# A change to a kernel

A Trainium2 kernel in raw Bass for eight cores. Each change is traced through the code before it is run; then its result is given, and at the end why.

## The inputs

From the reference program:

~~~python
D_MODEL = 1024
BATCH = 1
SEQ = 1024
DEPTH = 1
CHUNK = 64
EPS = 1e-6
A_WIDTH = 512
CONV_WIDTH_A = 3
N_HEADS = 8
N_KV_HEADS = 2
HEAD_DIM = 64
WINDOW = 128
WINDOW_CHUNKS = WINDOW // CHUNK
SGU_LEN = 128
SGU_GROUPS = 4
SGU_WIDTH = 512
SGU_GROUP_DIM = SGU_WIDTH // SGU_GROUPS
N_BRANCH = 3
BRANCH_WIDTH = 512
D_FF = 2816
CONV_WIDTH_F = 3
SPLIT_SIZES = (A_WIDTH, A_WIDTH, A_WIDTH,
               N_HEADS * HEAD_DIM, N_KV_HEADS * HEAD_DIM, N_KV_HEADS * HEAD_DIM,
               SGU_WIDTH, SGU_WIDTH,
               N_BRANCH * D_MODEL)
D_IN = sum(SPLIT_SIZES)
SPLIT_POINTS = [int(c) for c in np.cumsum(SPLIT_SIZES)[:-1]]
kernel_name = 'hybrid_gated_conv_swa_sgu_convffn'
_drawn_inputs = setup_inputs
def setup_inputs(seed: int = 0) -> dict:
    key = jax.random.key(seed)
    ks = jax.random.split(key, 17)
    f32 = jnp.float32
    nrm = lambda k, shape, scale: jax.random.normal(k, shape, f32) * scale
    return {
        'x': nrm(ks[0], (BATCH, SEQ, D_MODEL), 1.0),
        'mix_norm_g': 1.0 + nrm(ks[1], (DEPTH, D_MODEL), 0.02),
        'w_in': nrm(ks[2], (DEPTH, D_MODEL, D_IN), D_MODEL ** -0.5),
        'b_in': nrm(ks[3], (DEPTH, D_IN), 0.02),
        'conv_a_w': nrm(ks[4], (DEPTH, CONV_WIDTH_A, A_WIDTH), CONV_WIDTH_A ** -0.5),
        'q_norm_g': 1.0 + nrm(ks[5], (DEPTH, HEAD_DIM), 0.02),
        'k_norm_g': 1.0 + nrm(ks[6], (DEPTH, HEAD_DIM), 0.02),
        'attn_sink': nrm(ks[7], (DEPTH, N_HEADS), 0.5),
        'sgu_norm_g': 1.0 + nrm(ks[8], (DEPTH, SGU_WIDTH), 0.02),
        'sgu_w': nrm(ks[9], (DEPTH, SGU_GROUPS, SGU_LEN, SGU_LEN), SGU_LEN ** -0.5),
        'sgu_b': 1.0 + nrm(ks[10], (DEPTH, SGU_GROUPS, SGU_LEN), 0.02),
        'w_branch': nrm(ks[11], (DEPTH, N_BRANCH, BRANCH_WIDTH, D_MODEL), BRANCH_WIDTH ** -0.5),
        'w_out': nrm(ks[12], (DEPTH, D_MODEL, D_MODEL), D_MODEL ** -0.5),
        'ffn_norm_g': 1.0 + nrm(ks[13], (DEPTH, D_MODEL), 0.02),
        'w_up': nrm(ks[14], (DEPTH, D_MODEL, 2 * D_FF), D_MODEL ** -0.5),
        'conv_f_w': nrm(ks[15], (DEPTH, CONV_WIDTH_F, 2 * D_FF), CONV_WIDTH_F ** -0.5),
        'w_down': nrm(ks[16], (DEPTH, D_FF, D_MODEL), D_FF ** -0.5),
    }
def setup_inputs(seed=0):
    import zlib
    import numpy as np
    out = dict(_drawn_inputs(seed))
    spreads = {}
    factors = {'q_norm_g': 8.0,
     'k_norm_g': 8.0,
     'attn_sink': 8.0,
     'sgu_norm_g': 8.0,
     'sgu_b': 8.0,
     'ffn_norm_g': 4.257}
    for name, (base, spread) in spreads.items():
        noise = np.random.default_rng([zlib.crc32(name.encode()), seed]).standard_normal(out[name].shape)
        drawn = base * np.exp(spread * noise) if base else spread * noise
        out[name] = __import__('jax').numpy.asarray(drawn.astype(out[name].dtype))
    for name, factor in factors.items():
        out[name] = (out[name] * factor).astype(out[name].dtype)
    return out
~~~

## The kernel

This version passes the check below.

~~~python
from contextlib import ExitStack
import concourse.bass as bass
from concourse import mybir
F32 = mybir.dt.float32
F32R = mybir.dt.float32r
ALU = mybir.AluOpType
ACT = mybir.ActivationFunctionType
AX_X = mybir.AxisListType.X
CORES = 8
P = 128
SEQ = 1024
D = 1024
KD = D // P
BR = 512
KB = BR // P
OWN = SEQ // CORES
FRAME = 2 * OWN
HALO = 2
W = HALO + OWN
WA = 2 * HALO + OWN
T2 = FRAME - W
HD = 64
CHUNK = 64
SG = 4
SVV = BR + P
FF_TILES = 22
EPS = 1e-6
TILES = 10
BLOCK = KD * P
RING = 8
SPLIT = 3
DOWN_LAG = 2
C_MIX, C_FFN, C_BIAS = 0, 8, 16
N_BIAS = 45
C_CONVF = C_BIAS + N_BIAS
C_CONVA = C_CONVF + 2 * FF_TILES * 3
C_QG = C_CONVA + KB * 3
C_KG, C_SGU, C_SINK, C_MASK = C_QG + 1, C_QG + 2, C_QG + 6, C_QG + 16
C_HEADS = C_QG + 17
C_IDENT = C_HEADS + P
N_CONST = C_IDENT + P
Z_K, Z_Q, Z_U, Z_A, Z_GA, Z_GC, Z_GB, Z_OUT, Z_UP = 0, 1, 5, 9, 21, 37, 53, 69, 77
Z_END = Z_UP + 2 * FF_TILES
BIAS_OF = {Z_K: 0, Z_Q: 1, Z_U: 5, Z_GC: 9, Z_A: 17, Z_GA: 29, Z_GB: 37}
ACT_READS = list(range(Z_U, Z_A)) + list(range(Z_A, Z_GA, 3)) + list(range(Z_GA, Z_OUT, 2))
DVE_READS = [z for z in range(Z_END) if z not in ACT_READS]
DOWN_UNITS = FF_TILES // 2
SVV_UNITS = 3
STREAM = [("kq", i) for i in range(3)] + [("u", i) for i in range(2)] + [("a", i) for i in range(6)]
STREAM += [("svv", i) for i in range(SVV_UNITS)]
for _stage in ("ga", "gc", "gb"):
    STREAM += [(_stage, i) for i in range(KD)]
STREAM += [("out", i) for i in range(KD // 2)]
for _r in range(FF_TILES):
    STREAM += [("up", _r)]
    if _r % 2 == 0:
        STREAM += [("down", _r // 2)]
POOL_SPLITS = [0]
UNIT = {name: n for n, name in enumerate(STREAM)}
def unit_of(z):
    for z0, stage in ((Z_UP, "up"), (Z_OUT, "out"), (Z_GB, "gb"), (Z_GC, "gc"), (Z_GA, "ga"), (Z_A, "a"), (Z_U, "u"),
                      (Z_K, "kq")):
        if z >= z0:
            return UNIT[stage, (z - z0) // 2], (z - z0) % 2 * BLOCK
LAST_Z = {unit_of(z)[0]: z for z in range(Z_END)}
class Count:
    def __init__(self):
        self.n = 0
    def up(self):
        self.n += 1
        return self.n
def hybrid_layer(nc, x, w_kq, w_svv, w_u, w_gc, w_a, w_ga, w_gb, w_out, w_up, w_down, const, rows, sgu_wt,
                 alibi, out):
    with ExitStack() as ctx:
        def sb(name, shape, dt=F32):
            return ctx.enter_context(nc.sbuf_tensor(name, shape, dt))
        def sem(name):
            return ctx.enter_context(nc.semaphore(name))
        ring = sb("ring", [P, RING, 2 * BLOCK])
        split_hi = sb("split_hi", [P, SPLIT * 2 * BLOCK], F32R)
        split_lo = sb("split_lo", [P, SPLIT * 2 * BLOCK], F32R)
        const_sb = sb("const_sb", [P, N_CONST])
        rows_sb = sb("rows_sb", [P, SVV + SG * W])
        sgu_wt_sb = sb("sgu_wt_sb", [P, SG, P])
        ones = sb("ones", [P, P])
        eps = sb("eps", [P, 1])
        power = sb("power", [P, 1])
        xt = sb("xt", [P, KD, FRAME])
        rms_x = sb("rms_x", [P, FRAME])
        rs_x = sb("rs_x", [P, FRAME])
        h = sb("h", [P, KD, FRAME])
        k_own = sb("k_own", [P, 2, FRAME])
        q_main = sb("q_main", [P, 2, 4, CHUNK])
        q_halo = sb("q_halo", [P, P])
        q_scale = sb("q_scale", [P, 1])
        sv = sb("sv", [P, 2, SVV])
        sumsq = sb("sumsq", [P, 2])
        meansq = sb("meansq", [P, 2])
        rs_sv = sb("rs_sv", [P, 2])
        v_mid = sb("v_mid", [P, P])
        u = sb("u", [P, SG, W])
        sgu = sb("sgu", [P, SG, W])
        y_c = sb("y_c", [P, KB, W])
        peak = sb("peak", [P, TILES])
        sink_e = sb("sink_e", [P, TILES])
        denom = sb("denom", [P, TILES])
        y_b = sb("y_b", [P, KB, W])
        y_a = sb("y_a", [P, KB, W])
        merged = sb("merged", [P, KD, W])
        x1 = sb("x1", [P, KD, W])
        rms_x1 = sb("rms_x1", [P, W])
        rs_x1 = sb("rs_x1", [P, W])
        parts_hi = sb("parts_hi", [P, FF_TILES * OWN], F32R)
        parts_lo = sb("parts_lo", [P, FF_TILES * OWN], F32R)
        h_hi = parts_hi[:, 0:KD * FRAME].rearrange("p (k t) -> p k t", k=KD)
        h_lo = parts_lo[:, 0:KD * FRAME].rearrange("p (k t) -> p k t", k=KD)
        act_hi = parts_hi[:, :].rearrange("p (k t) -> p k t", k=FF_TILES)
        act_lo = parts_lo[:, :].rearrange("p (k t) -> p k t", k=FF_TILES)
        probs = sb("probs", [P, TILES * P])
        x1_sq = h[:, :, 0:W]
        xg = ring[:, RING - 1, :].rearrange("p (k t) -> p k t", k=KD)
        a_c, a_ch = (t[:, :, :].rearrange("p k t -> p (k t)")[:, 0:KB * WA].rearrange("p (j t) -> p j t", j=KB)
                     for t in (merged, x1))
        scratch = sb("scratch", [P, 4 * FRAME + 4 * 4 * W])
        place = [0]
        def short(n):
            place[0] += n
            assert place[0] <= scratch.shape[1]
            return scratch[:, place[0] - n:place[0]]
        x_sq = short(KD * FRAME).rearrange("p (k t) -> p k t", k=KD)
        place[0] = 0
        k_raw, k_sq, rms_k, rs_k = (short(FRAME) for _ in range(4))
        q_raw, q_sq, rms_q, rs_q = (short(4 * W) for _ in range(4))
        place[0] = 0
        probs_t = short(TILES * P)
        gate = short(4 * W).rearrange("p (j t) -> p j t", j=4)
        prod = short(2 * W).rearrange("p (j t) -> p j t", j=2)
        place[0] = 0
        x1_g = short(KD * W).rearrange("p (k t) -> p k t", k=KD)
        x1_rows = short(D)
        up_g, up_v = (short(2 * W).rearrange("p (s t) -> p s t", s=2) for _ in range(2))
        conv_g, conv_v = (short(2 * OWN).rearrange("p (s t) -> p s t", s=2) for _ in range(2))
        psum = ctx.enter_context(nc.psum_tensor("psum", [P, 8, 512], F32))
        def bank(n, width):
            return psum[:, n, 0:width]
        def banks(first, width):
            n = (width + 511) // 512
            return psum[:, first:first + n, :].rearrange("p a b -> p (a b)")[:, 0:width]
        def col(c):
            return const_sb[:, c:c + 1]
        def bias(z0, i):
            return col(C_BIAS + BIAS_OF[z0] + i)
        ident = const_sb[:, C_IDENT:C_IDENT + P]
        head_ones = const_sb[:, C_HEADS:C_HEADS + P]
        unit_in = [sem(f"unit_in{n}") for n in range(RING)]
        x_in = [sem(f"x_in{n}") for n in range(4)]
        const_in = sem("const_in")
        rows_in = sem("rows_in")
        sgu_wt_in = sem("sgu_wt_in")
        alibi_in = sem("alibi_in")
        k_in = sem("k_in")
        heads_in = sem("heads_in")
        out_done = sem("out_done")
        made = sem("made")
        masked = sem("masked")
        x_squared = sem("x_squared")
        x_gained = sem("x_gained")
        x_added = sem("x_added")
        x_summed = sem("x_summed")
        x_rooted = sem("x_rooted")
        x_scale = sem("x_scale")
        h_ready = sem("h_ready")
        h_split = sem("h_split")
        split_hi_done = sem("split_hi_done")
        split_done = sem("split_done")
        pool_split = sem("pool_split")
        z_done = sem("z_done")
        act_read = sem("act_read")
        dve_read = sem("dve_read")
        qk_biased = sem("qk_biased")
        qk_squared = sem("qk_squared")
        qk_summed = sem("qk_summed")
        qk_rooted = sem("qk_rooted")
        k_ready = sem("k_ready")
        q_ready = sem("q_ready")
        sv_done = sem("sv_done")
        sv_biased = sem("sv_biased")
        sv_gelu = sem("sv_gelu")
        sv_squared = sem("sv_squared")
        sv_mean = sem("sv_mean")
        sv_scale = sem("sv_scale")
        sv_ready = sem("sv_ready")
        v_ready = sem("v_ready")
        mixed = sem("mixed")
        mix_read = sem("mix_read")
        y_c_ready = sem("y_c_ready")
        scored = sem("scored")
        scores_read = sem("scores_read")
        shifted = sem("shifted")
        exps = sem("exps")
        probs_ready = sem("probs_ready")
        probs_turned = sem("probs_turned")
        probs_t_ready = sem("probs_t_ready")
        attended = sem("attended")
        y_b_ready = sem("y_b_ready")
        merge_add = sem("merge_add")
        x1_squared = sem("x1_squared")
        x1_added = sem("x1_added")
        x1_summed = sem("x1_summed")
        x1_rooted = sem("x1_rooted")
        x1_gained = sem("x1_gained")
        x1_turned = sem("x1_turned")
        x1_rows_ready = sem("x1_rows_ready")
        conv_done = sem("conv_done")
        silu_done = sem("silu_done")
        act_done = sem("act_done")
        act_hi_done = sem("act_hi_done")
        act_lo_done = sem("act_lo_done")
        down_used = sem("down_used")
        down_done = sem("down_done")
        out_ready = sem("out_ready")
        dve_step = sem("dve_step")
        def read_of(z):
            return (act_read, ACT_READS.index(z) + 1) if z in ACT_READS else (dve_read, DVE_READS.index(z) + 1)
        def split_index(n):
            stage, i = STREAM[n]
            return i if stage == "svv" else SVV_UNITS + i
        def loaded(n):
            return unit_in[n % RING], 16 * (n // RING + 1)
        def split_wait(i):
            if i in POOL_SPLITS:
                return pool_split, POOL_SPLITS.index(i) + 1
            return split_done, i + 1 - sum(p < i for p in POOL_SPLITS)
        def freed(n):
            return split_wait(split_index(n)) if STREAM[n][0] in ("svv", "down") else (z_done, LAST_Z[n] + 1)
        def unit_width(n):
            return KD * SVV - 2 * 2 * BLOCK if STREAM[n] == ("svv", 2) else 2 * BLOCK
        def split_slot(n):
            first = split_index(n) % SPLIT * 2 * BLOCK
            return slice(first, first + unit_width(n))
        block = ctx.enter_context(nc.Block())
        @block.sync
        def _(sp):
            pairs = {"kq": w_kq, "u": w_u, "a": w_a, "out": w_out, "up": w_up, "down": w_down}
            gated = {"gc": w_gc, "ga": w_ga, "gb": w_gb}
            def load(n):
                stage, i = STREAM[n]
                if n >= RING:
                    sp.wait_ge(*freed(n - RING))
                if n == RING - 1:
                    sp.wait_ge(z_done, Z_U)
                    sp.wait_ge(h_ready, KD)
                slot = ring[:, n % RING, :]
                if (stage, i) == ("kq", 2):
                    dst, src = slot[:, 0:BLOCK], w_kq[4]
                elif stage == "svv":
                    dst, src = slot[:, 0:unit_width(n)], w_svv[:, i * 2 * BLOCK:i * 2 * BLOCK + unit_width(n)]
                elif stage in gated:
                    dst, src = slot[:, 0:BLOCK + BR], gated[stage][i]
                else:
                    dst = slot.rearrange("p (b n) -> p b n", b=2)
                    src = pairs[stage][2 * i:2 * i + 2].rearrange("b p n -> p b n")
                sp.dma_start(dst, src).then_inc(unit_in[n % RING], 16)
            def load_x(n):
                sp.dma_start(xt[:, 2 * n:2 * n + 2, :], x[:, 2 * n:2 * n + 2, :]).then_inc(x_in[n], 16)
            load_x(0)
            sp.dma_start(const_sb[:, 0:C_HEADS], const[:, 0:C_HEADS]).then_inc(const_in, 16)
            sp.dma_start(ring[:, 0, 0:BLOCK], w_kq[0]).then_inc(k_in, 16)
            for n in range(1, 4):
                load_x(n)
            sp.dma_start(ring[:, 0, BLOCK:2 * BLOCK], w_kq[1]).then_inc(unit_in[0], 16)
            load(1)
            sp.dma_start(const_sb[:, C_HEADS:N_CONST], const[:, C_HEADS:N_CONST]).then_inc(heads_in, 16)
            for n in range(2, len(STREAM)):
                load(n)
                if STREAM[n] == ("svv", SVV_UNITS - 1):
                    sp.dma_start(rows_sb[:, :], rows.to_broadcast([P, SVV + SG * W])).then_inc(rows_in, 16)
                    sp.dma_start(sgu_wt_sb[:, :, :], sgu_wt).then_inc(sgu_wt_in, 16)
                if STREAM[n] == ("ga", 1):
                    sp.dma_start(probs[:, :], alibi).then_inc(alibi_in, 16)
            for half in range(2):
                cols = slice(half * 512, (half + 1) * 512)
                sp.wait_ge(out_ready, half + 1)
                sp.dma_start(out[:, cols], x1_rows[:, cols]).then_inc(out_done, 16)
            sp.wait_ge(out_done, 32)
        @block.gpsimd
        def _(pool):
            pool.memset(ones[:, :], 1.0).then_inc(made, 1)
            pool.memset(eps[:, :], EPS).then_inc(made, 1)
            pool.memset(power[:, :], -0.5).then_inc(made, 1)
            pool.memset(q_halo[:, :], 0.0).then_inc(made, 1)
            pool.wait_ge(made, 4)
            pool.memset(k_own[HD:P, 0, :], 0.0).then_inc(made, 1)
            pool.wait_ge(made, 5)
            pool.memset(k_own[0:HD, 1, :], 0.0).then_inc(made, 1)
            pool.wait_ge(made, 6)
            def split_unit(n):
                part = split_slot(n)
                pool.wait_ge(split_hi_done, split_index(n) + 1)
                pool.tensor_tensor(split_lo[:, part], ring[:, n % RING, :], split_hi[:, part].bitcast(F32),
                                   ALU.subtract).then_inc(pool_split, 1)
                pool.wait_ge(*split_wait(split_index(n)))
            split_unit(UNIT["svv", 0])
            pool.wait_ge(sgu_wt_in, 16)
            pool.memset(sgu_wt_sb[CHUNK:P, :, 0:CHUNK], 0.0).then_inc(masked, 1)
            pool.wait_ge(masked, 1)
            for grp in range(2):
                pool.wait_ge(sv_squared, grp + 1)
                pool.tensor_scalar(meansq[:, grp:grp + 1], sumsq[:, grp:grp + 1], 1.0 / BR, EPS,
                                   ALU.mult, ALU.add).then_inc(sv_mean, 1)
                pool.wait_ge(sv_mean, grp + 1)
                pool.tensor_tensor(rs_sv[:, grp:grp + 1], meansq[:, grp:grp + 1], power[:, :],
                                   ALU.pow).then_inc(sv_scale, 1)
            pool.wait_ge(sv_biased, 4)
            pool.wait_ge(sv_scale, 2)
            pool.tensor_copy(v_mid[0:HD, :], sv[0:HD, 1, BR:SVV]).then_inc(v_ready, 1)
            pool.wait_ge(v_ready, 1)
            pool.tensor_copy(v_mid[HD:P, :], sv[HD:P, 0, BR:SVV]).then_inc(v_ready, 1)
            pool.wait_ge(v_ready, 2)
            for i in range(1, KD):
                pool.wait_ge(x1_squared, i + 1)
                pool.tensor_tensor(x1_sq[:, 0, :], x1_sq[:, 0, :], x1_sq[:, i, :], ALU.add).then_inc(x1_added, 1)
                pool.wait_ge(x1_added, i)
        @block.scalar
        def _(act):
            def split_unit(n):
                stage, i = STREAM[n]
                act.wait_ge(*loaded(n))
                if stage == "down" and i >= SPLIT:
                    act.wait_ge(down_used, 2 * (i - SPLIT + 1))
                elif stage == "down":
                    act.wait_ge(sv_done, 4)
                act.activation(split_hi[:, split_slot(n)], ring[:, n % RING, 0:unit_width(n)],
                               ACT.Copy).then_inc(split_hi_done, 1)
            def read(z, dst, func, c, width=W):
                act.wait_ge(z_done, z + 1)
                act.activation(dst, bank(z % 4, width), func, bias=col(C_BIAS + c)).then_inc(act_read, 1)
            for n in range(4):
                act.wait_ge(x_in[n], 16)
                act.activation(x_sq[:, 2 * n:2 * n + 2, :], xt[:, 2 * n:2 * n + 2, :], ACT.Square).then_inc(x_squared, 1)
            act.wait_ge(made, 2)
            act.wait_ge(x_summed, 1)
            act.activation(rms_x[:, :], bank(5, FRAME), ACT.Sqrt, bias=eps[:, :], scale=1.0 / D).then_inc(x_rooted, 1)
            act.wait_ge(const_in, 16)
            def add_bias(z, rows_of, squares_of):
                act.wait_ge(*read_of(z))
                act.activation(squares_of, rows_of, ACT.Square, bias=col(C_BIAS + z)).then_inc(qk_squared, 1)
                act.activation(rows_of, rows_of, ACT.Identity, bias=col(C_BIAS + z)).then_inc(qk_biased, 1)
            add_bias(Z_K, k_raw, k_sq)
            act.wait_ge(h_ready, KD)
            act.activation(h_hi, h[:, :, :], ACT.Copy).then_inc(h_split, 1)
            for j in range(4):
                add_bias(Z_Q + j, q_raw[:, j * W:(j + 1) * W], q_sq[:, j * W:(j + 1) * W])
            act.wait_ge(qk_summed, 1)
            act.activation(rms_k, bank(4, FRAME), ACT.Sqrt, bias=eps[:, :], scale=1.0 / HD).then_inc(qk_rooted, 1)
            for g in range(SG):
                read(Z_U + g, u[:, g, :], ACT.Gelu_apprx_tanh, BIAS_OF[Z_U] + g)
            for j in range(KB):
                read(Z_A + 3 * j, a_c[:, j, :], ACT.Identity, BIAS_OF[Z_A] + 3 * j, WA)
                if j == 0:
                    act.wait_ge(qk_summed, 2)
                    act.activation(rms_q.rearrange("p (a b) -> p a b", a=2), psum[:, 6:8, 0:2 * W], ACT.Sqrt,
                                   bias=eps[:, :], scale=1.0 / HD).then_inc(qk_rooted, 1)
                if j == KB - 2:
                    for i in range(SVV_UNITS):
                        split_unit(UNIT["svv", i])
            for grp in range(2):
                rows_v = sv[:, grp, 0:BR]
                act.wait_ge(sv_biased, 2 * grp + 2)
                act.activation(rows_v, rows_v, ACT.Gelu_apprx_tanh).then_inc(sv_gelu, 1)
                act.wait_ge(sv_gelu, grp + 1)
                unused_squares = (y_c, y_b)[grp][:, :, :].rearrange("p j t -> p (j t)")[:, 0:BR]
                act.activation(unused_squares, rows_v, ACT.Square, accum_out=sumsq[:, grp:grp + 1]).then_inc(sv_squared, 1)
            act.wait_ge(q_ready, 8)
            def sigmoid(z0, i, done):
                n = done + i
                if n >= 4:
                    z_before = (Z_GA, Z_GC, Z_GB)[(n - 4) // KD] + 2 * ((n - 4) % KD) + 1
                    act.wait_ge(*read_of(z_before))
                read(z0 + 2 * i, gate[:, n % 4, :], ACT.Sigmoid, BIAS_OF[z0] + i)
            for i in range(KD):
                sigmoid(Z_GA, i, 0)
                if i == 5:
                    act.wait_ge(shifted, 2)
                    act.activation(probs[:, :], probs[:, :], ACT.Exp).then_inc(exps, 1)
                    act.activation(sink_e[:, :], sink_e[:, :], ACT.Exp).then_inc(exps, 1)
            for i in range(KD):
                sigmoid(Z_GC, i, KD)
                if i == 2:
                    act.wait_ge(probs_turned, 1)
                    act.activation(probs_t, banks(4, TILES * P), ACT.Copy).then_inc(probs_t_ready, 1)
            for i in range(KD):
                sigmoid(Z_GB, i, 2 * KD)
            for i in range(KD):
                act.wait_ge(*read_of(Z_OUT + i))
                act.activation(x1_sq[:, i, :], x1[:, i, :], ACT.Square).then_inc(x1_squared, 1)
            act.wait_ge(x1_summed, 1)
            act.activation(rms_x1[:, :], bank(4, W), ACT.Sqrt, bias=eps[:, :], scale=1.0 / D).then_inc(x1_rooted, 1)
            act.wait_ge(x1_turned, 1)
            act.activation(x1_rows[:, :], banks(6, D), ACT.Copy).then_inc(x1_rows_ready, 1)
            split_unit(UNIT["down", 0])
            for r in range(FF_TILES):
                act.wait_ge(conv_done, 2 * r + 1)
                act.activation(conv_g[:, r % 2, :], conv_g[:, r % 2, :], ACT.Silu).then_inc(silu_done, 1)
                act.wait_ge(act_done, r + 1)
                act.activation(act_hi[:, r, :], conv_v[:, r % 2, :], ACT.Copy).then_inc(act_hi_done, 1)
                if r % 2 and r < FF_TILES - 1:
                    split_unit(UNIT["down", (r + 1) // 2])
        @block.vector
        def _(dve):
            n = Count()
            def stepped(instruction):
                instruction.then_inc(dve_step, 1)
                dve.wait_ge(dve_step, n.up())
            def split_unit(m):
                part = split_slot(m)
                dve.wait_ge(split_hi_done, split_index(m) + 1)
                dve.tensor_tensor(split_lo[:, part], ring[:, m % RING, 0:unit_width(m)], split_hi[:, part].bitcast(F32),
                                  ALU.subtract).then_inc(split_done, 1)
            dve.wait_ge(const_in, 16)
            adds = 0
            for c in range(4):
                dve.wait_ge(x_in[c], 16)
                for k in range(2 * c, 2 * c + 2):
                    dve.tensor_scalar(xg[:, k, :], xt[:, k, :], col(C_MIX + k), None, ALU.mult).then_inc(x_gained, 1)
                dve.wait_ge(x_squared, c + 1)
                for k in range(max(2 * c, 1), 2 * c + 2):
                    if adds:
                        dve.wait_ge(x_added, adds)
                    dve.tensor_tensor(x_sq[:, 0, :], x_sq[:, 0, :], x_sq[:, k, :], ALU.add).then_inc(x_added, 1)
                    adds += 1
            dve.tensor_scalar(q_scale[:, :], col(C_QG), HD ** -0.5, None, ALU.mult).then_inc(dve_step, 1)
            n.up()
            dve.wait_ge(x_rooted, 1)
            dve.reciprocal(rs_x[:, :], rms_x[:, :]).then_inc(x_scale, 1)
            dve.wait_ge(x_scale, 1)
            def scale_product(z, dst, width=W):
                dve.wait_ge(z_done, z + 1)
                dve.tensor_tensor(dst, bank(z % 4, width), rs_x[:, FRAME - width:FRAME], ALU.mult).then_inc(dve_read, 1)
            scale_product(Z_K, k_raw, FRAME)
            scale_product(Z_Q, q_raw[:, 0:W])
            dve.wait_ge(x_gained, KD)
            for k in range(KD):
                dve.tensor_tensor(h[:, k, :], xg[:, k, :], rs_x[:, :], ALU.mult).then_inc(h_ready, 1)
            for j in range(1, 4):
                scale_product(Z_Q + j, q_raw[:, j * W:(j + 1) * W])
            dve.wait_ge(h_split, 1)
            dve.wait_ge(h_ready, KD)
            dve.tensor_tensor(h_lo, h[:, :, :], h_hi.bitcast(F32), ALU.subtract).then_inc(h_split, 1)
            dve.wait_ge(qk_rooted, 1)
            stepped(dve.reciprocal(rs_k, rms_k))
            dve.wait_ge(made, 6)
            dve.wait_ge(qk_biased, 1)
            for g in range(2):
                half = slice(g * HD, (g + 1) * HD)
                dve.scalar_tensor_tensor(out=k_own[half, g, :], in0=k_raw[half, :], scalar=const_sb[half, C_KG:C_KG + 1],
                                         in1=rs_k[half, :], op0=ALU.mult, op1=ALU.mult).then_inc(k_ready, 1)
            def norm_q(j):
                dve.wait_ge(qk_rooted, 2)
                dve.wait_ge(qk_biased, 5)
                every = slice(j * W, (j + 1) * W)
                main, halo = slice(j * W + HALO, (j + 1) * W), slice(j * W, j * W + HALO)
                stepped(dve.reciprocal(rs_q[:, every], rms_q[:, every]))
                dve.scalar_tensor_tensor(out=q_main[:, :, j, :], in0=q_raw[:, main].rearrange("p (c t) -> p c t", t=CHUNK),
                                         scalar=q_scale[:, :], in1=rs_q[:, main].rearrange("p (c t) -> p c t", t=CHUNK),
                                         op0=ALU.mult, op1=ALU.mult).then_inc(q_ready, 1)
                dve.scalar_tensor_tensor(out=q_halo[:, j * HALO:(j + 1) * HALO], in0=q_raw[:, halo], scalar=q_scale[:, :],
                                         in1=rs_q[:, halo], op0=ALU.mult, op1=ALU.mult).then_inc(q_ready, 1)
            def taps(dst, src, width, w0, done):
                stepped(dve.tensor_scalar(dst, src[:, 2:2 + width], col(w0 + 2), None, ALU.mult))
                stepped(dve.scalar_tensor_tensor(out=dst, in0=src[:, 1:1 + width], scalar=col(w0 + 1), in1=dst,
                                                 op0=ALU.mult, op1=ALU.add))
                dve.scalar_tensor_tensor(out=dst, in0=src[:, 0:width], scalar=col(w0), in1=dst,
                                         op0=ALU.mult, op1=ALU.add).then_inc(done, 1)
            def branch_a(j):
                z = Z_A + 3 * j
                dve.wait_ge(*read_of(z))
                dve.wait_ge(z_done, z + 2)
                dve.scalar_tensor_tensor(out=a_ch[:, j, :], in0=bank((z + 1) % 4, WA), scalar=bias(Z_A, 3 * j + 1),
                                         in1=a_c[:, j, :], op0=ALU.add, op1=ALU.mult).then_inc(dve_read, 1)
                dve.wait_ge(*read_of(z + 1))
                stepped(dve.tensor_scalar(a_ch[:, j, 0:2 * HALO], a_ch[:, j, 0:2 * HALO], col(C_MASK), None, ALU.mult))
                taps(y_a[:, j, :], a_ch[:, j, :], W, C_CONVA + 3 * j, dve_step)
                dve.wait_ge(dve_step, n.up())
                dve.wait_ge(z_done, z + 3)
                dve.scalar_tensor_tensor(out=y_a[:, j, :], in0=bank((z + 2) % 4, W), scalar=bias(Z_A, 3 * j + 2),
                                         in1=y_a[:, j, :], op0=ALU.add, op1=ALU.mult).then_inc(dve_read, 1)
            for j in range(KB):
                branch_a(j)
                if j in (1, 2):
                    norm_q(j - 1)
                if j == KB - 2:
                    split_unit(UNIT["svv", 1])
                    split_unit(UNIT["svv", 2])
            norm_q(2)
            norm_q(3)
            dve.wait_ge(rows_in, 16)
            for grp in range(2):
                for half in range(2):
                    cols = slice(half * SVV // 2, (half + 1) * SVV // 2)
                    dve.wait_ge(sv_done, 2 * grp + half + 1)
                    dve.tensor_tensor(sv[:, grp, cols], bank(4 + 2 * grp + half, SVV // 2), rows_sb[:, cols],
                                      ALU.add).then_inc(sv_biased, 1)
            tiles = probs[:, :].rearrange("p (a b) -> p a b", b=P)
            sink = const_sb[:, C_SINK:C_SINK + TILES]
            def scale_sv():
                for grp in range(2):
                    dve.wait_ge(sv_scale, grp + 1)
                    dve.wait_ge(sv_squared, grp + 1)
                    dve.tensor_scalar(sv[:, grp, 0:BR], sv[:, grp, 0:BR], rs_sv[:, grp:grp + 1], None,
                                      ALU.mult).then_inc(sv_ready, 1)
            def branch_c():
                for g in range(SG):
                    dve.wait_ge(mixed, 2 * (g // 2) + 2)
                    dve.scalar_tensor_tensor(out=sgu[:, g, :], in0=psum[:, 6 + g // 2, g % 2 * W:(g % 2 + 1) * W],
                                             scalar=col(C_SGU + g), in1=rows_sb[:, SVV + g * W:SVV + (g + 1) * W],
                                             op0=ALU.mult, op1=ALU.add).then_inc(mix_read, 1)
                    dve.wait_ge(mix_read, g + 1)
                    dve.wait_ge(*read_of(Z_U + g))
                    dve.tensor_tensor(y_c[:, g, :], sgu[:, g, :], u[:, g, :], ALU.mult).then_inc(y_c_ready, 1)
            def shift_scores():
                dve.wait_ge(alibi_in, 16)
                dve.wait_ge(scored, 1)
                dve.tensor_tensor(probs[:, :], banks(4, TILES * P), probs[:, :], ALU.add).then_inc(scores_read, 1)
                dve.wait_ge(scores_read, 1)
                stepped(dve.tensor_reduce(peak[:, :], tiles, AX_X, ALU.max))
                stepped(dve.tensor_tensor(peak[:, :], peak[:, :], sink, ALU.max))
                dve.tensor_tensor(tiles, tiles, peak[:, :].unsqueeze(2).to_broadcast([P, TILES, P]),
                                  ALU.subtract).then_inc(shifted, 1)
                dve.tensor_tensor(sink_e[:, :], sink, peak[:, :], ALU.subtract).then_inc(shifted, 1)
            def scale_probs():
                dve.wait_ge(exps, 2)
                stepped(dve.tensor_reduce(denom[:, :], tiles, AX_X, ALU.add))
                stepped(dve.tensor_tensor(denom[:, :], denom[:, :], sink_e[:, :], ALU.add))
                stepped(dve.reciprocal(denom[:, :], denom[:, :]))
                dve.tensor_tensor(tiles, tiles, denom[:, :].unsqueeze(2).to_broadcast([P, TILES, P]),
                                  ALU.mult).then_inc(probs_ready, 1)
            def attention_out():
                dve.wait_ge(attended, 1)
                for g in range(2):
                    half = slice(g * HD, (g + 1) * HD)
                    for c in range(2):
                        dve.tensor_copy(y_b[half, :, HALO + c * CHUNK:HALO + (c + 1) * CHUNK],
                                        psum[half, 7 - 3 * c, g * 256:(g + 1) * 256].rearrange("p (j t) -> p j t", t=CHUNK)
                                        ).then_inc(y_b_ready, 1)
                    dve.tensor_copy(y_b[half, :, 0:HALO],
                                    psum[half, 5, g * 4 * HALO:(g + 1) * 4 * HALO].rearrange("p (j t) -> p j t", t=HALO)
                                    ).then_inc(y_b_ready, 1)
            def merge(z0, i, done):
                m = done + i
                z = z0 + 2 * i + 1
                dve.wait_ge(*read_of(z - 1))
                dve.wait_ge(z_done, z + 1)
                if not done:
                    dve.tensor_tensor(merged[:, i, :], bank(z % 4, W), gate[:, m % 4, :], ALU.mult).then_inc(dve_read, 1)
                    return
                if m >= KD + 2:
                    dve.wait_ge(merge_add, m - KD - 1)
                dve.tensor_tensor(prod[:, m % 2, :], bank(z % 4, W), gate[:, m % 4, :], ALU.mult).then_inc(dve_read, 1)
                dve.wait_ge(*read_of(z))
                if done == 2 * KD:
                    dve.wait_ge(merge_add, i + 1)
                dve.tensor_tensor(merged[:, i, :], merged[:, i, :], prod[:, m % 2, :], ALU.add).then_inc(merge_add, 1)
            scale_sv()
            for i in range(KD):
                merge(Z_GA, i, 0)
                if i == 2:
                    branch_c()
                if i == 4:
                    shift_scores()
                if i == 6:
                    scale_probs()
            dve.wait_ge(*read_of(Z_GA + 2 * KD - 1))
            for i in range(KD):
                merge(Z_GC, i, KD)
                if i == 5:
                    attention_out()
            for i in range(KD):
                merge(Z_GB, i, 2 * KD)
            for i in range(KD):
                z = Z_OUT + i
                dve.wait_ge(z_done, z + 1)
                dve.tensor_tensor(x1[:, i, :], bank(z % 4, W), xt[:, i, T2:FRAME], ALU.add).then_inc(dve_read, 1)
                dve.wait_ge(*read_of(z))
                dve.tensor_scalar(x1_g[:, i, :], x1[:, i, :], col(C_FFN + i), None, ALU.mult).then_inc(x1_gained, 1)
            dve.wait_ge(x1_rooted, 1)
            stepped(dve.reciprocal(rs_x1[:, :], rms_x1[:, :]))
            stepped(dve.tensor_scalar(rs_x1[:, 0:HALO], rs_x1[:, 0:HALO], col(C_MASK), None, ALU.mult))
            for r in range(FF_TILES):
                s = r % 2
                z = Z_UP + 2 * r
                for i, (up, conv) in enumerate(((up_g, conv_g), (up_v, conv_v))):
                    dve.wait_ge(z_done, z + i + 1)
                    dve.tensor_tensor(up[:, s, :], bank((z + i) % 4, W), rs_x1[:, :], ALU.mult).then_inc(dve_read, 1)
                    dve.wait_ge(*read_of(z + i))
                    if r >= 2 and i == 0:
                        dve.wait_ge(act_lo_done, r - 1)
                    taps(conv[:, s, :], up[:, s, :], OWN, C_CONVF + 6 * r + 3 * i, conv_done)
                if r % 2 == 0:
                    split_unit(UNIT["down", r // 2])
                dve.wait_ge(conv_done, 2 * r + 2)
                dve.wait_ge(silu_done, r + 1)
                dve.tensor_tensor(conv_v[:, s, :], conv_v[:, s, :], conv_g[:, s, :], ALU.mult).then_inc(act_done, 1)
                dve.wait_ge(act_hi_done, r + 1)
                dve.tensor_tensor(act_lo[:, r, :], conv_v[:, s, :], act_hi[:, r, :].bitcast(F32),
                                  ALU.subtract).then_inc(act_lo_done, 1)
            dve.wait_ge(x1_rows_ready, 1)
            for half in range(2):
                cols = slice(half * 512, (half + 1) * 512)
                dve.wait_ge(down_done, half + 1)
                dve.tensor_tensor(x1_rows[:, cols], bank(4 + half, 512), x1_rows[:, cols], ALU.add).then_inc(out_ready, 1)
        @block.tensor
        def _(pe):
            def product(z, moving, width=W, tiles=KD, first=0, ready=None):
                n, at = unit_of(z)
                pe.wait_ge(*((k_in, 16) if z == Z_K else loaded(n)))
                if z >= 4:
                    pe.wait_ge(*read_of(z - 4))
                for k in range(tiles):
                    if ready:
                        pe.wait_ge(*ready(k))
                    mm = pe.matmul(bank(z % 4, width), ring[:, n % RING, at + k * P:at + (k + 1) * P],
                                   moving[:, k, first:first + width], start=k == 0, stop=k == tiles - 1)
                mm.then_inc(z_done, 1)
            def from_h(z, width=W):
                product(z, h, width, first=FRAME - width, ready=lambda k: (h_ready, k + 1))
            def from_xg(z, width=W):
                product(z, xg, width, first=FRAME - width, ready=lambda k: (x_gained, k + 1))
            def sums(dst, of, squares):
                return pe.matmul(dst, of, squares, start=True, stop=True)
            from_xg(Z_K, FRAME)
            pe.wait_ge(made, 1)
            pe.wait_ge(x_added, KD - 1)
            sums(bank(5, FRAME), ones[:, :], x_sq[:, 0, :]).then_inc(x_summed, 1)
            for j in range(4):
                from_xg(Z_Q + j)
            pe.wait_ge(heads_in, 16)
            pe.wait_ge(qk_squared, 1)
            sums(bank(4, FRAME), head_ones, k_sq).then_inc(qk_summed, 1)
            for g in range(SG):
                from_h(Z_U + g)
            pe.wait_ge(qk_squared, 5)
            sums(bank(6, 2 * W), head_ones, q_sq[:, 0:2 * W])
            sums(bank(7, 2 * W), head_ones, q_sq[:, 2 * W:4 * W]).then_inc(qk_summed, 1)
            def conv_products(j):
                from_h(Z_A + 3 * j, WA)
                from_h(Z_A + 3 * j + 1, WA)
                from_h(Z_A + 3 * j + 2)
            for j in range(KB):
                conv_products(j)
            pe.wait_ge(h_split, 2)
            pe.wait_ge(qk_rooted, 2)
            for grp in range(2):
                tokens = slice(grp * OWN, (grp + 1) * OWN)
                for half in range(2):
                    for k in range(KD):
                        cols = slice(k * SVV + half * SVV // 2, k * SVV + (half + 1) * SVV // 2)
                        pe.wait_ge(*split_wait(0))
                        if cols.stop > 2 * BLOCK:
                            pe.wait_ge(*split_wait(1))
                        if cols.stop > 4 * BLOCK:
                            pe.wait_ge(*split_wait(2))
                        for part, (a, w) in enumerate(((h_hi, split_hi), (h_hi, split_lo), (h_lo, split_hi))):
                            mm = pe.matmul(bank(4 + 2 * grp + half, SVV // 2), a[:, k, tokens], w[:, cols],
                                           start=k == 0 and part == 0, stop=k == KD - 1 and part == 2)
                    mm.then_inc(sv_done, 1)
            def mix():
                pe.wait_ge(sv_ready, 2)
                pe.wait_ge(sv_biased, 4)
                pe.wait_ge(masked, 1)
                for g in range(SG):
                    cols = slice(g * P, (g + 1) * P)
                    first = g % 2 * W
                    pe.matmul(psum[:, 6 + g // 2, first:first + HALO], sv[:, 0, cols], sgu_wt_sb[:, g, P - HALO:P],
                              start=True, stop=True)
                    pe.matmul(psum[:, 6 + g // 2, first + HALO:first + W], sv[:, 1, cols], sgu_wt_sb[:, g, :],
                              start=True, stop=True).then_inc(mixed, 1)
            def score():
                pe.wait_ge(q_ready, 8)
                pe.wait_ge(k_ready, 2)
                pe.wait_ge(qk_rooted, 2)
                pe.wait_ge(mix_read, 2)
                for c in range(2):
                    window = ((OWN, CHUNK), (CHUNK, CHUNK)) if c == 0 else ((OWN, P),)
                    for g in range(2):
                        for pair in range(2):
                            at = (2 * g + pair) * P
                            for first, width in window:
                                pe.matmul(psum[:, 4 + c, at:at + width],
                                          q_main[:, c, 2 * pair:2 * pair + 2, :].rearrange("p j t -> p (j t)"),
                                          k_own[:, g, first:first + width], start=True, stop=True)
                                at += width
                for g in range(2):
                    mm = pe.matmul(psum[:, 6, g * P:(g + 1) * P], q_halo[:, :], k_own[:, g, 0:P], start=True, stop=True)
                mm.then_inc(scored, 1)
            def turn_probs():
                pe.wait_ge(probs_ready, 1)
                for t in range(TILES):
                    cols = slice(t * P, (t + 1) * P)
                    mm = pe.transpose(banks(4, TILES * P)[:, cols], probs[:, cols], ident)
                mm.then_inc(probs_turned, 1)
            def attend():
                pe.wait_ge(probs_t_ready, 1)
                pe.wait_ge(v_ready, 2)
                pe.wait_ge(mix_read, SG)
                pe.matmul(bank(7, 512), v_mid[:, :], probs_t[:, 0:512], start=True, stop=True)
                pe.matmul(bank(4, 512), sv[:, 1, BR:SVV], probs_t[:, 512:1024], start=True, stop=True)
                for g in range(2):
                    first = 1024 + g * P
                    mm = pe.matmul(psum[:, 5, g * 4 * HALO:(g + 1) * 4 * HALO], sv[:, 0, BR:SVV],
                                   probs_t[:, first:first + 4 * HALO], start=True, stop=True)
                mm.then_inc(attended, 1)
            for i in range(KD):
                from_h(Z_GA + 2 * i)
                product(Z_GA + 2 * i + 1, y_a, tiles=KB, ready=lambda k: read_of(Z_A + 3 * k + 2))
                if i == 1:
                    mix()
                if i == 3:
                    score()
            for i in range(KD):
                from_h(Z_GC + 2 * i)
                product(Z_GC + 2 * i + 1, y_c, tiles=KB, ready=lambda k: (y_c_ready, k + 1))
                if i == 1:
                    turn_probs()
                if i == 4:
                    attend()
            pe.wait_ge(y_b_ready, 6)
            for i in range(KD):
                from_h(Z_GB + 2 * i)
                product(Z_GB + 2 * i + 1, y_b, tiles=KB)
            for i in range(KD):
                product(Z_OUT + i, merged, ready=lambda k: (merge_add, KD + k + 1))
            for i in range(KD):
                pe.wait_ge(*read_of(Z_OUT + i))
                mm = pe.transpose(banks(6, D)[:, i * P:(i + 1) * P], x1[:, i, HALO:W], ident)
            mm.then_inc(x1_turned, 1)
            def down(r):
                d = r // 2
                pe.wait_ge(*split_wait(SVV_UNITS + d))
                pe.wait_ge(act_lo_done, r + 1)
                for half in range(2):
                    first = d % SPLIT * 2 * BLOCK + r % 2 * D + half * 512
                    cols = slice(first, first + 512)
                    for part, (a, w) in enumerate(((act_hi, split_hi), (act_hi, split_lo), (act_lo, split_hi))):
                        mm = pe.matmul(bank(4 + half, 512), a[:, r, :], w[:, cols], start=r == 0 and part == 0,
                                       stop=r == FF_TILES - 1 and part == 2)
                    if r == FF_TILES - 1:
                        mm.then_inc(down_done, 1)
                if r < FF_TILES - 1:
                    mm.then_inc(down_used, 1)
            for r in range(FF_TILES):
                for z in (Z_UP + 2 * r, Z_UP + 2 * r + 1):
                    product(z, x1_g, ready=lambda k: (x1_gained, k + 1))
                    if z == Z_UP:
                        pe.wait_ge(x1_added, KD - 1)
                        sums(bank(4, W), ones[:, :], x1_sq[:, 0, :]).then_inc(x1_summed, 1)
                if r == DOWN_LAG:
                    pe.wait_ge(x1_rooted, 1)
                if r >= DOWN_LAG:
                    down(r - DOWN_LAG)
            for r in range(FF_TILES - DOWN_LAG, FF_TILES):
                down(r)
def blocks(w, cols):
    import numpy as np
    k = w.shape[0] // P
    w = w[:, cols].reshape(k, P, len(cols) // P, P)
    return np.ascontiguousarray(w.transpose(2, 1, 0, 3)).reshape(len(cols) // P, P, k * P)
def build(nc, shapes):
    args = [nc.dram_tensor(k, s, F32, kind="ExternalInput").ap() for k, s in shapes]
    out = nc.dram_tensor("out", (OWN, D), F32, kind="ExternalOutput").ap()
    hybrid_layer(nc, *args, out)
def kernel(**inputs):
    import concourse.bacc as bacc
    import numpy as np
    from concourse.bass_utils import run_bass_kernel_spmd
    a = {k: np.asarray(v) for k, v in inputs.items()}
    f = np.float32
    ab, ac, ah, qo, ko, vo, uo, so, go = 0, 512, 1024, 1536, 2048, 2176, 2304, 2816, 3328
    tile = np.arange(P)
    half = np.arange(HD)
    every = np.arange(D)
    q_cols = np.concatenate([np.concatenate([qo + j * HD + half, qo + (4 + j) * HD + half]) for j in range(4)])
    u_cols = uo + np.arange(BR)
    a_cols = np.concatenate([np.concatenate([ac + j * P + tile, ah + j * P + tile, ab + j * P + tile]) for j in range(KB)])
    gate_cols = {n: go + n * D + every for n in range(3)}
    heads = q_cols - qo
    w_in, b_in, wb = a["w_in"][0], a["b_in"][0], a["w_branch"][0]
    ff = np.concatenate([np.concatenate([r * P + tile, FF_TILES * P + r * P + tile]) for r in range(FF_TILES)])
    def gated(n, rows):
        return np.concatenate([blocks(w_in, gate_cols[n]), blocks(wb[n][rows], every)], axis=2)
    svv_cols = np.concatenate([so + np.arange(BR), vo + tile])
    bias_cols = np.concatenate([ko + tile, q_cols, u_cols, gate_cols[2], a_cols, gate_cols[0], gate_cols[1]])
    row = np.arange(P)
    sink = np.zeros((P, TILES), f)
    slope = np.zeros((P, TILES), f)
    for t in range(8):
        head = 4 * (t // 2 % 2) + 2 * (t % 2) + row // CHUNK
        sink[:, t] = a["attn_sink"][0][head]
        slope[:, t] = 2.0 ** -(head + 1.0)
    rows_halo = np.arange(4 * HALO)
    for g in range(2):
        head = 4 * g + rows_halo // HALO
        sink[rows_halo, 8 + g] = a["attn_sink"][0][head]
        slope[rows_halo, 8 + g] = 2.0 ** -(head + 1.0)
    query = np.zeros((P, TILES), int)
    key = np.zeros((TILES, P), int)
    for t in range(8):
        query[:, t] = OWN + t // 4 * CHUNK + row % CHUNK
        key[t] = np.concatenate([OWN + half, CHUNK + half]) if t < 4 else OWN + row
    query[rows_halo, 8:] = (OWN - HALO + rows_halo % HALO)[:, None]
    key[8:] = row
    dist = (-slope[:, :, None] * np.abs(query[:, :, None] - key[None])).astype(f)
    heads_of = (row[:, None] // HD == row[None, :] // HD).astype(f)
    conv_f = a["conv_f_w"][0][:, ff].reshape(3, 2 * FF_TILES, P).transpose(2, 1, 0).reshape(P, -1)
    conv_a = a["conv_a_w"][0].reshape(3, KB, P).transpose(2, 1, 0).reshape(P, -1)
    sgu_b = a["sgu_b"][0]
    shared = {
        "w_kq": blocks(w_in, np.concatenate([ko + tile, q_cols])),
        "w_svv": w_in[:, svv_cols].reshape(KD, P, SVV).transpose(1, 0, 2).reshape(P, KD * SVV),
        "w_u": blocks(w_in, u_cols),
        "w_gc": gated(2, np.arange(BR)),
        "w_a": blocks(w_in, a_cols),
        "w_ga": gated(0, np.arange(BR)),
        "w_gb": gated(1, heads),
        "w_out": blocks(a["w_out"][0], every),
        "w_up": blocks(a["w_up"][0], ff),
        "w_down": a["w_down"][0].reshape(FF_TILES, P, D),
    }
    rows = np.concatenate([b_in[svv_cols], np.concatenate([sgu_b[:, P - HALO:], sgu_b], axis=1).reshape(-1)])[None, :]
    sgu_wt = a["sgu_w"][0].transpose(2, 0, 1)
    padded = np.concatenate([np.zeros((OWN, D), f), a["x"][0]])
    in_maps = []
    shared = {k: np.ascontiguousarray(v) for k, v in shared.items()}
    rows, sgu_wt = np.ascontiguousarray(rows), np.ascontiguousarray(sgu_wt)
    for core in range(CORES):
        frame = padded[core * OWN:core * OWN + FRAME]
        const = np.concatenate([
            a["mix_norm_g"][0].reshape(KD, P).T, a["ffn_norm_g"][0].reshape(KD, P).T, b_in[bias_cols].reshape(-1, P).T,
            conv_f, conv_a, np.tile(a["q_norm_g"][0], 2)[:, None], np.tile(a["k_norm_g"][0], 2)[:, None],
            a["sgu_norm_g"][0].reshape(SG, P).T, sink, np.full((P, 1), float(core > 0), f), heads_of, np.eye(P, dtype=f),
        ], axis=1)
        alibi = dist.copy()
        if core == 0:
            alibi[np.broadcast_to(key[None] < OWN, alibi.shape)] = -1e30
        in_maps.append({
            "x": np.ascontiguousarray(frame.reshape(FRAME, KD, P).transpose(2, 1, 0)), **shared,
            "const": np.ascontiguousarray(const), "rows": rows, "sgu_wt": sgu_wt,
            "alibi": np.ascontiguousarray(alibi.reshape(P, TILES * P)),
        })
    in_maps = [{f"in_{k}": v for k, v in m.items()} for m in in_maps]
    nc = bacc.Bacc("TRN2", target_bir_lowering=False, num_devices=1)
    build(nc, [(k, v.shape) for k, v in in_maps[0].items()])
    r = run_bass_kernel_spmd(nc, in_maps, core_ids=list(range(CORES)))
    return np.concatenate([r.results[c]["out"] for c in range(CORES)])[None]
~~~

## The check

Each version is built for the chip and then run in the instruction-level simulator with its race detector on. The run must end, and the outputs must be finite and agree with the reference within bounds. A version can fail by a data race, a semaphore race, a deadlock, NaN or inf, wrong values, a read of memory that it has not written, or a refusal by the build. The simulator fills memory that was never written with NaN and refuses most reads of bytes that still belong to an earlier tile. The race detector takes semaphore waits and drains, with what follows from them, as order. Queue order serves between TensorE's matmuls and transposes, except in the row-tile case below; on another engine it does not order a compute instruction's write after an earlier compute instruction's read, whatever the distance. It also counts as data races, when nothing orders them, two engines on one PSUM bank and 32-partition quadrant, reads included; two matmuls from different row tiles of one tiling mode into one bank and quadrant; and two Pool instructions in which different Q7 cores both read or both write the same 16 partitions, the cores being counted from each operand's start partition. A wait on an engine's compute instruction covers its earlier compute instructions. Most reads of SBUF or PSUM bytes last written under another tensor's name are refused, padding included.

## Change 1, to the kernel above

~~~diff
--- before.py
+++ after.py
@@ -29,7 +29,8 @@
 BLOCK = KD * P
 RING = 8
 SPLIT = 3
-DOWN_LAG = 2
+DOWN_LAG = 3
+LAST_COLS = 256
 C_MIX, C_FFN, C_BIAS = 0, 8, 16
 N_BIAS = 45
 C_CONVF = C_BIAS + N_BIAS
@@ -278,11 +279,11 @@
                     sp.dma_start(sgu_wt_sb[:, :, :], sgu_wt).then_inc(sgu_wt_in, 16)
                 if STREAM[n] == ("ga", 1):
                     sp.dma_start(probs[:, :], alibi).then_inc(alibi_in, 16)
-            for half in range(2):
-                cols = slice(half * 512, (half + 1) * 512)
-                sp.wait_ge(out_ready, half + 1)
+            for first, past in ((0, 2), (2, 3), (3, 4)):
+                cols = slice(first * LAST_COLS, past * LAST_COLS)
+                sp.wait_ge(out_ready, past)
                 sp.dma_start(out[:, cols], x1_rows[:, cols]).then_inc(out_done, 16)
-            sp.wait_ge(out_done, 32)
+            sp.wait_ge(out_done, 48)
         @block.gpsimd
         def _(pool):
             pool.memset(ones[:, :], 1.0).then_inc(made, 1)
@@ -605,10 +606,10 @@
                 dve.tensor_tensor(act_lo[:, r, :], conv_v[:, s, :], act_hi[:, r, :].bitcast(F32),
                                   ALU.subtract).then_inc(act_lo_done, 1)
             dve.wait_ge(x1_rows_ready, 1)
-            for half in range(2):
-                cols = slice(half * 512, (half + 1) * 512)
-                dve.wait_ge(down_done, half + 1)
-                dve.tensor_tensor(x1_rows[:, cols], bank(4 + half, 512), x1_rows[:, cols], ALU.add).then_inc(out_ready, 1)
+            for i in range(D // LAST_COLS):
+                cols = slice(i * LAST_COLS, (i + 1) * LAST_COLS)
+                dve.wait_ge(down_done, i + 1)
+                dve.tensor_tensor(x1_rows[:, cols], banks(4, D)[:, cols], x1_rows[:, cols], ALU.add).then_inc(out_ready, 1)
         @block.tensor
         def _(pe):
             def product(z, moving, width=W, tiles=KD, first=0, ready=None):
@@ -738,12 +739,13 @@
                 d = r // 2
                 pe.wait_ge(*split_wait(SVV_UNITS + d))
                 pe.wait_ge(act_lo_done, r + 1)
-                for half in range(2):
-                    first = d % SPLIT * 2 * BLOCK + r % 2 * D + half * 512
-                    cols = slice(first, first + 512)
+                width = 512 if r < FF_TILES - 1 else LAST_COLS
+                for at in range(0, D, width):
+                    first = d % SPLIT * 2 * BLOCK + r % 2 * D + at
+                    cols = slice(first, first + width)
                     for part, (a, w) in enumerate(((act_hi, split_hi), (act_hi, split_lo), (act_lo, split_hi))):
-                        mm = pe.matmul(bank(4 + half, 512), a[:, r, :], w[:, cols], start=r == 0 and part == 0,
-                                       stop=r == FF_TILES - 1 and part == 2)
+                        mm = pe.matmul(banks(4, D)[:, at:at + width], a[:, r, :], w[:, cols], start=r == 0 and part == 0,
+                                       stop=r == FF_TILES - 1 and part == 2 and (at + width) % 512 == 0)
                     if r == FF_TILES - 1:
                         mm.then_inc(down_done, 1)
                 if r < FF_TILES - 1:
~~~

### Trace

1. The diff, in order.
 - `DOWN_LAG` goes from 2 to 3 and `LAST_COLS = 256` is new. This affects when PE issues `down(r - DOWN_LAG)` and the `x1_rooted` wait.
 - SP output loop: three DMAs of `x1_rows` columns 0:512, 512:768 and 768:1024. They wait on `out_ready` 2, 3 and 4, and the final wait on `out_done` is 48.
 - DVE tail: four adds of 256 columns. Each reads `banks(4, D)[:, cols]`, waits on `down_done` i+1 and increments `out_ready`.
 - PE `down(r)`: width 512 for r < 21 and 256 for r = 21. It writes PSUM banks 4 and 5, changes the `stop` expression, and increments `down_done` once per piece at r = 21.

2. Lag 3: can PE and ACT wait on each other? ACT runs `split_unit(UNIT["down", (r + 1) // 2])` after odd r, and for i >= 3 it waits on `down_used` 2*(i-2).
 - First such trip: r = 5, i = 3, wait 2. That needs `down(0)` and `down(1)`, which PE issues in its trips 3 and 4. Trip 4 needs `act_lo_done` 2 and the split of down unit 0, both finished before DVE's trip 5.
 - Middle: r = 11, i = 6, wait 8. That needs `down(7)`, issued in PE trip 10, which waits on `act_lo_done` 8 and down unit 3. ACT made that unit's hi half after r = 5.
 - Last: r = 19, i = 10, wait 16. That needs `down(15)`, in PE trip 18, with `act_lo_done` 16.
 In each case the required PE trip comes before the up product that ACT's own trip r already consumed. No cycle arises here.

3. Does the lag stall the ring loads? `freed(n)` for a down unit is `split_wait(...)`, which DVE meets at its even trips. For an up unit it is `z_done`. Neither depends on `down_used` except through ACT's hi splits, which step 2 showed to be met. For the last group, the loop `range(FF_TILES - DOWN_LAG, FF_TILES)` covers r = 19, 20 and 21, while the main loop covers 0 to 18. Each tile is used exactly once, and `down_used` reaches 21 against a maximum wait of 16.

4. Does a longer lag let something be overwritten early? `act_hi` and `act_lo` have one slot per r, so there is no reuse. `split_hi` and `split_lo` have three slots. Unit i has split index 3+i, hence slot i % 3, and its overwrite waits for both uses of unit i-3. DVE's `split_lo` write waits on `split_hi_done`, whose increment follows ACT's `down_used` wait. `conv_v` is guarded by `act_lo_done`, which involves no PE. The reuse is ordered.

5. Bank 4 at the first down: `sums(bank(4, W), ...)` is issued at r = 0 and ACT reads it into `rms_x1`. PE reaches `if r == DOWN_LAG: pe.wait_ge(x1_rooted, 1)` at r = 3, immediately before `down(0)`. ACT's read is therefore complete before PE writes bank 4 again. Bank 5 was last read by DVE in `attention_out`, before `y_b_ready` 6, which PE waited for. Closed.

6. Accumulation flags. `start=r == 0 and part == 0` fires only at width 512, once per bank: at = 0 in bank 4 and at = 512 in bank 5. At r = 21 no piece has `start`, so all four pieces add where the bits are set. Weight columns for r = 21: d = 10, slot 1, first = 2048 + 1024 + at, with at = 0, 256, 512, 768. The last slice ends at 4096, the end of slot 1. Each output piece stays inside one bank. `stop` is true only at at = 256 and 768; the Trainium skill, on the PSUM page, says the last flag has no observable effect and a synchronised read of a partial sum is allowed. By that page, the values are right on hardware if access is ordered.

7. SP's tail. `out_ready` 2 means DVE quarters 0 and 1 are done, 3 adds quarter 2 and 4 adds quarter 3. Each DMA's columns match its count. All increments come from DVE, one per add, and three DMAs give 48. `x1_rows` was written by ACT before `x1_rows_ready`, which DVE waits on first. This tail is ordered.

8. Now DVE's reads against PE's remaining writes at r = 21. PE issues:
 - at = 0: three matmuls into bank 4, columns 0:256, then `down_done` = 1.
 - at = 256: three matmuls into bank 4, columns 256:512, then `down_done` = 2.
 - at = 512: bank 5, columns 0:256, then 3.
 - at = 768: bank 5, columns 256:512, then 4.
 Between pieces there is no `pe.wait_ge`; both waits stand above the `for at` loop. DVE at i = 0 runs `dve.wait_ge(down_done, 1)` and then reads `banks(4, D)[:, 0:256]`, which is bank 4 on all 128 partitions.

9. Does anything order that read against the at = 256 matmuls? DVE has no wait on `down_done` 2 before the first read. PE waits on nothing that DVE posts after that add; its last DVE waits are `split_wait(13)` and `act_lo_done` 22, both earlier. The two accesses touch disjoint columns, but the Trainium skill's PSUM page says a collision is by bank and quadrant, whatever the address, and the check counts it so. The earlier form waited for all of bank 4 before reading, with PE then in bank 5. Halving the piece to 256 puts two pieces in one bank.

10. The other pieces. i = 1 reads bank 4 while PE writes bank 5 or is finished: clean. i = 2 waits on 3 and reads bank 5, columns 0:256, while PE's at = 768 matmuls write bank 5, columns 256:512: the same conflict again. i = 3 waits on 4, clean.

11. Weighing. The lag change, the reuse of slots, the flags, the column arithmetic and the output DMAs all hold. The fault is DVE's i = 0 add reading bank 4 beside PE's unordered matmuls of the second quarter, repeated in bank 5. It needs no particular timing, since no semaphore chain connects the pair in either direction. Nothing earlier in the run fails. The forecast is a data race reported as a PSUM bank conflict at the tail.

Verdict before the run: it fails with a data race (chance of passing: 4 in 100).

### Result

The version failed with a data race.

~~~text
PsumBankConflict: PSUM bank conflict (core 0): DVE READ(psum) and the earlier PE WRITE(psum) both use PSUM bank 4, partitions 0-31, and nothing orders them: the earlier instruction is PE instruction #1149 and engine DVE is only synchronized with PE instructions through #1146.
Prior Instruction I-3792 :  PE Matmult out=[dt.float32@psum_set+2304:[[4096, 128], [1, 256]]] in=[dt.float32r@split_hi_set+3328:[[6144, 128], [1, 256]], dt.float32r@parts_lo_set+2688:[[2816, 128], [1, 128]]] start_tensor_calc=False stop_tensor_calc=True tile_size=(128, 128) tile_position=(0, 0)  update:S[down_done]++1
Current Instruction I-1424 : DVE TensorTensor wait:S[down_done]>=1 out=[dt.float32@scratch_set+1040:[[3104, 128], [1, 256]]] in=[dt.float32@psum_set+2048:[[4096, 128], [1, 256]], dt.float32@scratch_set+1040:[[3104, 128], [1, 256]]] op=AluOpType.add  update:S[out_ready]++1
~~~

## Trying a fix

Steps 8 and 9 found it. DVE's I-1424 reads `psum_set+2048` after `down_done` 1, which covers PE through #1146; PE's #1149, I-3792, writes bank 4 at `psum_set+2304`. The repair tried here finishes each bank before its first quarter is read; step 10's bank 5 likewise.

~~~diff
--- before.py
+++ after.py
@@ -609,5 +609,5 @@
             for i in range(D // LAST_COLS):
                 cols = slice(i * LAST_COLS, (i + 1) * LAST_COLS)
-                dve.wait_ge(down_done, i + 1)
+                dve.wait_ge(down_done, i // 2 * 2 + 2)
                 dve.tensor_tensor(x1_rows[:, cols], banks(4, D)[:, cols], x1_rows[:, cols], ALU.add).then_inc(out_ready, 1)
         @block.tensor
~~~

The four adds now wait for 2, 2, 4 and 4. Count 2 follows PE's last write to bank 4 and count 4 its last to bank 5, so no read shares a bank with an unordered write. PE posts four increments and waits on none of these adds, so no cycle arises. The lag, the quarter adds and the three output DMAs stay. The remaining risk is a later fault hidden by this one, which steps 2 to 7 make small. Chance of passing: 95 in 100.

The patched version passed the check.

The run confirms that waiting for 2, 2, 4 and 4 removes the fault; the patched version was not run on a chip. The patch cures it, since each bank's reads follow PE's last write there. It gives up the overlap of the i = 0 and i = 2 adds with PE's second piece in the same bank. Counts 1 and 3 now serve no wait, so PE's last tile could return to 512-column pieces, if the four waits became 1, 1, 2 and 2 to match its two increments.

## Why change 1 failed

The deciding rule stands in the check and on the Trainium skill's PSUM page: two engines collide per bank and quadrant, even on disjoint columns. Before the change each `down_done` count followed PE's last write to a whole bank, so DVE read bank 4 when PE could only be in bank 5 or finished. The same page says overlapping accesses raise `PSUM_COLLISION` and can corrupt reads, so a chip is exposed whenever the two overlap (not run on a chip).

The trace in hindsight. Step 9 decided it, on step 8's finding that PE has no wait between pieces.

Step 10's second conflict, the i = 2 add against the at = 768 matmuls in bank 5, follows from the code but was not reported. In the patched version that add waits for `down_done` 4, PE's last increment.

The patched version keeps `DOWN_LAG = 3`, the quarter adds and the three output DMAs, so its pass agrees with steps 2 to 7. It tests those parts together, none of them alone.

To carry over. When a PSUM result is handed over in smaller pieces, check that each of the producer's writes to that bank and quadrant, not only those to the columns that the consumer reads, is ordered against the read: either the count that the consumer waits for covers the write, or the write waits for the read.
